# A change to a kernel

A Trainium2 kernel in Tile for eight cores. Each change is traced through the code before it is run; then its result is given, and at the end why.

## The inputs

From the reference program:

~~~python
D_MODEL = 1024
BATCH = 1
SEQ = 256
DEPTH = 2
HEAD_DIM = 64
RWKV_DIM = 3 * D_MODEL // 8
CONV_DIM = D_MODEL // 4
ATTN_DIM = D_MODEL - RWKV_DIM - CONV_DIM
RWKV_HEADS = RWKV_DIM // HEAD_DIM
CONV_GROUPS = CONV_DIM // HEAD_DIM
ATTN_HEADS = ATTN_DIM // HEAD_DIM
DECAY_LORA = 32
ICLR_LORA = 32
VRES_LORA = 16
GATE_LORA = 64
RWKV_IN = 3 * RWKV_DIM + DECAY_LORA + ICLR_LORA + GATE_LORA
CONV_IN = 3 * CONV_DIM
ATTN_IN = 3 * ATTN_DIM
N_IN = RWKV_IN + CONV_IN + ATTN_IN
CONV_WIDTH = 3
DILATED_PATTERNS = ((128, 1), (512, 4), (2048, 16))
ATTN_BLOCK = 128
DIL_SPAN = ATTN_BLOCK * 16
ROPE_THETA = 10000.0
D_FF = 3584
N_EXPERTS = 8
TOP_K = 2
MOE_BLOCK = 128
N_DENSE = (DEPTH + 1) // 2
N_MOE = DEPTH // 2
NORM_EPS = 1e-6
GN_EPS = 64e-5
kernel_name = 'hybrid_rwkv7_shortconv_dilatedattn_moe'
~~~

The reference program's inputs, by name, type and shape, before any split over the cores:

~~~text
x: bfloat16 [1, 256, 1024]
mix_norm: bfloat16 [2, 1024]
w_in: bfloat16 [2, 1024, 3200]
tshift_mu: bfloat16 [2, 1280]
vres_w_in: bfloat16 [1, 1024, 16]
vres_mu: bfloat16 [1, 16]
vres_v0: bfloat16 [1, 384]
vres_v2: bfloat16 [1, 16, 384]
decay_w0: bfloat16 [2, 384]
decay_w2: bfloat16 [2, 32, 384]
iclr_a0: bfloat16 [2, 384]
iclr_a2: bfloat16 [2, 32, 384]
gate_g2: bfloat16 [2, 64, 384]
k_k: bfloat16 [2, 384]
k_a: bfloat16 [2, 384]
r_k: bfloat16 [2, 6, 64]
ln_x_w: bfloat16 [2, 384]
ln_x_b: bfloat16 [2, 384]
conv_w: bfloat16 [2, 3, 256]
conv_out_norm: bfloat16 [2, 4, 64]
q_norm: bfloat16 [2, 64]
k_norm: bfloat16 [2, 64]
attn_out_norm: bfloat16 [2, 6, 64]
w_o: bfloat16 [2, 1024, 1024]
ffn_norm: bfloat16 [2, 1024]
dense_wg: bfloat16 [1, 1024, 3584]
dense_wu: bfloat16 [1, 1024, 3584]
dense_wd: bfloat16 [1, 3584, 1024]
router: bfloat16 [1, 1024, 8]
moe_wg: bfloat16 [1, 8, 1024, 3584]
moe_wu: bfloat16 [1, 8, 1024, 3584]
moe_wd: bfloat16 [1, 8, 3584, 1024]
~~~

## The kernel

This version passes the check below. Parts that the changes do not touch are left out, as marked.

~~~python
import numpy as np
from concourse import mybir, bass
BF = mybir.dt.bfloat16
F32 = mybir.dt.float32
FR = mybir.dt.float32r
F16 = mybir.dt.float16
ALU = mybir.AluOpType
AF = mybir.ActivationFunctionType
AX = mybir.AxisListType
GROUPS = [list(range(8))]
CHIP = ("core_a", "core_b", "hbm")
N1, N2 = 5, 9
def input_shard_spec():
    return {
        "w_o": (None, None, CHIP),
        "dense_wg": (None, None, CHIP),
        "dense_wu": (None, None, CHIP),
        "dense_wd": (None, CHIP, None),
        "moe_wg": (None, CHIP, None, None),
        "moe_wu": (None, CHIP, None, None),
        "moe_wd": (None, CHIP, None, None),
    }
def _tables():
# ... lines 24 to 42 left out
    f["sin"] = np.concatenate([-sn, sn], 2).reshape(128, 128)
    m["m2"] = np.concatenate([c > r, c >= r], 1)
    for b in (1, 2, 4, 8, 16, 32, 64):
        m["up%d" % b] = (r // (2 * b) == c // (2 * b)) & (c % (2 * b) >= b) & (r % (2 * b) < b)
# ... lines 47 to 55 left out
def kernel(tc, ins, outs):
    nc = tc.nc
    V, A, G, P, SY = nc.vector, nc.scalar, nc.gpsimd, nc.tensor, nc.sync
    tab, tab16, off, masks = _tables()
    import ml_dtypes
    tabd = nc.inline_tensor(tab)
    tabd16 = nc.inline_tensor(tab16)
    idd = nc.inline_tensor(np.eye(128, dtype=np.float32).astype(ml_dtypes.bfloat16))
    pm = np.zeros((8, 128, 40), np.float32)
    for c in range(8):
        pm[c, :, 0] = c < 6
        pm[c, :, 1] = c >= 6
        pm[c, :, 2] = c >= 2
        pm[c, :, 3] = c < 2
        pm[c, :, 4 + c] = 1
    pm[:, :, 16:24] = np.arange(8) * 256 + 1
    pm[:, :, 24:40] = np.arange(16)[None, None, :] * 128 + np.arange(128)[None, :, None] + 1
    pmd = nc.inline_tensor(pm)
    open_ = []
    def pool(**kw):
        ctx = tc.tile_pool(**kw)
        p = ctx.__enter__()
        open_.append(ctx)
        return p
    def close():
        open_.pop().__exit__(None, None, None)
    ps = pool(name="ps", bufs=5, space=bass.MemoryType.PSUM)
    cst = pool(name="cst", bufs=1)
    xch = pool(name="xch", bufs=1)
    m1 = pool(name="m1", bufs=N1)
    lwb = pool(name="lwb", bufs=1)
    wk = pool(name="wk", bufs=1)
    lwa = pool(name="lwa", bufs=1)
    grp = ["r"]
    def pst(shape=(128, 512), dt=F32):
        g = grp[0]
        return ps.tile(list(shape), dt, name="p" + g, tag=g, bufs=5 if g == "r" else 3)
    SHARE = {"EC": "EA", "sc": "SB", "pe": "EB", "peT": "qT", "BV": "e2", "rk": "lwt", "G10": "kk2", "G11": "tw", "XF0": "th",
             "XF1": "sg", "crb": "ai", "YC": "XX0", "YA": "XX1", "tcm": "q2", "asq": "qj", "xsq": "q1", "KBt": "Dg", "yn": "k2",
             "cy": "RB", "csq": "e1", "XA": "dv", "A2": "ta", "an": "KB", "RF": "G20", "gu": "qT", "gth": "G21", "yT0": "hs0", "yT1": "hs1", "yT2": "hs2", "yT3": "hs3", "ff0": "ae0", "ff1": "ae1", "xu": "gth"}
    def wt(name, shape, dt=F32, bufs=1):
        return wk.tile(shape, dt, name=name, tag=SHARE.get(name, name), bufs=bufs)
    def tt(out, a, b, op, eng=None):
        (eng or V).tensor_tensor(out=out, in0=a, in1=b, op=op)
    def mul(out, a, b, eng=None):
        tt(out, a, b, ALU.mult, eng)
    def add(out, a, b, eng=None):
        tt(out, a, b, ALU.add, eng)
    def sub(out, a, b, eng=None):
        tt(out, a, b, ALU.subtract, eng)
    def ts(out, a, s1, s2, o0, o1=None, eng=None):
        if o1 is None:
            (eng or V).tensor_scalar(out=out, in0=a, scalar1=s1, scalar2=None, op0=o0)
        else:
            (eng or V).tensor_scalar(out=out, in0=a, scalar1=s1, scalar2=s2, op0=o0, op1=o1)
    def stt(out, a, s, b, o0, o1):
        V.scalar_tensor_tensor(out=out, in0=a, scalar=s, in1=b, op0=o0, op1=o1)
    def act(out, a, f=AF.Copy, **kw):
        A.activation(out, a, f, **kw)
    def mm(out, l, r, start=True, stop=True):
        P.matmul(out, lhsT=l, rhs=r, start=start, stop=stop)
    def bc(ap, n):
        return ap[:, None, :].to_broadcast([ap.shape[0], n, ap.shape[1]])
    mhalf = cst.tile([128, 8], F32, name="mhalf")
    def rsq(t):
        n = int(np.prod(t.shape[1:]))
        h = mhalf[:t.shape[0], :n]
        if len(t.shape) == 3:
            h = h.rearrange("p (a b) -> p a b", a=t.shape[1])
        G.tensor_tensor(out=t[:], in0=t[:], in1=h, op=ALU.pow)
    ORD = {mybir.EngineType.PE, mybir.EngineType.Activation, mybir.EngineType.DVE, mybir.EngineType.Pool}
    ms = tc.manual_schedule(engines=ORD)
    ms.__enter__()
    wrm = cst.tile([128, 512], BF, name="wrm")
# ... lines 130 to 133 left out
    x0 = lwa.tile([128, 2, 1024], BF, name="x0")
    xsrc = ins["x"][0].rearrange("(t p) d -> p t d", p=128)
    SY.dma_start(out=x0[:], in_=xsrc)
    idb = cst.tile([128, 128], BF, name="idb")
    SY.dma_start(out=idb[:], in_=idd[:, :])
    stG = cst.tile([8, 128], BF, name="stG")
    SY.dma_start(out=stG[:], in_=ins["mix_norm"][0].rearrange("(k p) -> k p", p=128))
    stA = cst.tile([16, 128], BF, name="stA")
    stC = cst.tile([16, 128], BF, name="stC")
    lr = cst.tile([128, 2, 3, 64], BF, name="lr")
    V.memset(lr[:], 0.0)
    stB = cst.tile([64, 128], BF, name="stB")
# ... lines 146 to 153 left out
    lwx = lwb.tile([128, 8192], BF, name="lwx", tag="lwx")
    win = [lwa.tile([128, 8, 768], BF, name="win0"), lwx[:, 0:6144].rearrange("p (k n) -> p k n", k=8)]
    V.memset(win[1][:, :, 704:768], 0.0)
    def load_win(l):
        w = win[l]
        src = ins["w_in"][l].rearrange("(k p) n -> p k n", p=128)
        SY.dma_start(out=w[:, :, 192:320], in_=src[:, :, 1152:1280])
        for i in range(3):
            SY.dma_start(out=w[:, :, i * 64:(i + 1) * 64], in_=src[:, :, bass.ds(hr + i * 384, 64)])
        if l == 1:
            SY.dma_start(out=w[:, :, 704:720], in_=ins["vres_w_in"][0].rearrange("(k p) n -> p k n", p=128))
    def load_win2(l):
        w = win[l]
        src = ins["w_in"][l].rearrange("(k p) n -> p k n", p=128)
        for i in range(3):
            SY.dma_start(out=w[:, :, 512 + i * 64:512 + (i + 1) * 64], in_=src[:, :, bass.ds(ha + 2048 + i * 384, 64)])
        for i in range(3):
            SY.dma_start(out=w[:, :, 320 + i * 64:320 + (i + 1) * 64], in_=src[:, :, bass.ds(hc + 1280 + i * 256, 64)])
    load_win(0)
    rows, nrow = {}, {"A": 0, "B": 0, "C": 0}
    def prow(st, name, src, e, n=64, nr=2):
        r = nrow[st]
        nrow[st] += nr
        rows[name] = (st, r)
        t = {"A": stA, "B": stB, "C": stC}[st]
        if n == 128:
            e.dma_start(out=t[r:r + nr, :], in_=src)
        else:
            e.dma_start(out=t[r:r + nr, :].rearrange("r (h n) -> r h n", h=2)[:, :, :n], in_=src[:, None, :].to_broadcast([nr, 2, n]))
    _, Gpid, Ghr, Gha, Ghc = reg["G"]
    Ahr = reg["A"][2]
    T = cst.tile([128, tab.shape[1]], F32, name="tabs")
    T16 = cst.tile([128, tab16.shape[1]], BF, name="tabs16")
    NE = off["lm"][0]
# ... lines 188 to 192 left out
    lv = cst.tile([128, 64], BF, name="lv")
# ... lines 194 to 197 left out
        G.dma_start(out=lr[b:b + 32, :, 0, :], in_=l3("decay_w2")[:, :, bass.ds(Ghr, 64)])
        G.dma_start(out=lr[b + 32:b + 64, :, 1, :], in_=l3("iclr_a2")[:, :, bass.ds(Ghr, 64)])
        G.dma_start(out=lr[b:b + 64, :, 2, :], in_=l3("gate_g2")[:, :, bass.ds(Ghr, 64)])
# ... lines 201 to 205 left out
    qkn = cst.tile([128, 2, 2, 64], BF, name="qkn")
    for i, nm in enumerate(("q_norm", "k_norm")):
        SY.dma_start(out=qkn[:, :, i, :], in_=ins[nm][None, :, :].to_broadcast([128, 2, 64]))
    pmt = cst.tile([128, 40], F32, name="pmt")
    SY.dma_start(out=pmt[:], in_=pmd[bass.ds(pid, 1)].rearrange("o p c -> (o p) c"))
    xown = lwa.tile([128, 2, 128], BF, name="xown")
    SY.dma_start(out=xown[:], in_=xsrc[:, :, bass.ds(pid * 128, 128)])
# ... lines 213 to 223 left out
    wo = [lwa.tile([128, 2, 8, 128], BF, name="wo0"), lwx[:, 6144:8192].rearrange("p (u r n) -> p u r n", u=2, r=8)]
    def load_wo(l, us=(1, 0), after=None):
        s = ins["w_o"][l].rearrange("(u r p) n -> p u r n", u=2, r=8)
        for u in us:
            if after is not None:
                for h in (0, 64):
                    V.tensor_copy(wo[l][h:h + 1, u, 0, 0:1], after[h:h + 1])
            for h in range(2):
                SY.dma_start(out=wo[l][h * 64:h * 64 + 64, u], in_=s[:, u])
    load_wo(0)
    wgu = lwa.tile([128, 8, 2, 448], BF, name="wgu")
    SY.dma_start(out=wgu[:, :, 0, :], in_=ins["dense_wg"][0].rearrange("(k p) n -> p k n", p=128))
    SY.dma_start(out=wgu[:, :, 1, :], in_=ins["dense_wu"][0].rearrange("(k p) n -> p k n", p=128))
    wdn = lwa.tile([112, 4, 1024], BF, name="wdn")
# ... lines 238 to 241 left out
    rown = cst.tile([128, 8], BF, name="rown")
# ... lines 243 to 246 left out
    def mload(pl, cnt, after=None, at=None):
        for i in range(cnt):
# ... lines 249 to 253 left out
            else:
                t = pl.tile([128, 8, 512] if n != "d" else [128, 4, 1024], BF, name="mw", tag="mw")
            if after is not None and i == 0:
                V.tensor_copy(t[0:1, 0, 0:1], after[0:1])
            if n == "d":
# ... lines 259 to 264 left out
    def tb(k, a=0, b=None):
        o, n = off[k]
        return (T16 if k in masks else T)[:, o + a:o + (n if b is None else b)]
    ones = cst.tile([128, 128], F32, name="ones")
    V.memset(ones[:], 1.0)
    onesr = cst.tile([128, 128], FR, name="onesr")
    V.tensor_copy(onesr[:], ones[:])
    idr = cst.tile([128, 128], FR, name="idr")
    blk2 = cst.tile([128, 2], FR, name="blk2")
    onesb = cst.tile([128, 128], BF, name="onesb")
    V.memset(onesb[:], 1.0)
    vfirst = cst.tile([128, 128], F32, name="vfirst")
    cumt = cst.tile([128, 129], F32, name="cumt")
    V.memset(cumt[:], 0.0)
    pars, hps = {}, {}
    def prep(st):
        t, n = {"A": (stA, 16), "B": (stB, 64), "C": (stC, 16)}[st]
        pp = pst()
        mm(pp[:, :n], t[:, :], idb[:n, :n])
        par = cst.tile([128, n], F32, name="par" + st)
        V.tensor_copy(par[:], pp[:, :n])
        pars[st] = par
        hp = cst.tile([128, n], F32, name="hp" + st)
        ts(hp[:], par[:], 0.5, None, ALU.mult)
        hps[st] = hp
    def pc(nm, l):
        st, r = rows[nm]
        return pars[st][:, r + l:r + l + 1]
    def hpc(nm, l):
        st, r = rows[nm]
        return hps[st][:, r + l:r + l + 1]
    def warm(n, g="a"):
        o = grp[0]
        grp[0] = g
        p = pst()
        grp[0] = o
        for i in range(n):
            mm(p[:], wrm[:, 0:128], wrm[:])
    grp[0] = "a"
# ... lines 304 to 306 left out
    parG = cst.tile([128, 8], F32, name="parG")
    V.tensor_copy(parG[:], pp[:, :8])
    X0 = lwa.tile([128, 8, 2, 258], BF, name="X0")
    V.memset(X0[:, :, :, 0:2], 0.0)
    grp[0] = "r"
    pB0, pA0 = pst(), pst()
    ssq = wt("ssq0", [128, 2])
    sqj = lwa.tile([128, 2, 1024], BF, name="sqj")
    act(sqj[:, 0], x0[:, 0], AF.Square, accum_out=ssq[:, 0:1])
    for k in range(8):
        grp[0] = "r" if 3 <= k < 6 else "a"
# ... lines 318 to 322 left out
        act(X0[:, k, 0, 2:258], src, scale=g)
        stt(X0[:, k, 1, 2:258], src, g, X0[:, k, 0, 2:258], ALU.mult, ALU.subtract)
    act(sqj[:, 1], x0[:, 1], AF.Square, accum_out=ssq[:, 1:2])
    grp[0] = "r"
    def rstd_of(ssq_ap):
        rst = wt("rst", [128, 2], bufs=2)
        ts(rst[:], ssq_ap, 1.0 / 1024, 1e-6, ALU.mult, ALU.add)
        rsq(rst)
        return rst
    def ssq_recv(X):
        s = wt("ssqr", [128, 2], bufs=2)
        v = X[:, :, 258:262].bitcast(F32)
        V.tensor_reduce(out=s[:], in_=v.rearrange("p r t -> p t r"), axis=AX.X, op=ALU.add)
        return s
    def bcast_rstd(rst):
        D = wt("Dg", [128, 258], FR)
        act(D[:, 130:258], tb("id"), scale=rst[:, 1:2])
        ts(D[:, 0:130], tb("ish"), rst[:, 0:1], None, ALU.mult)
        p = pst()
        mm(p[:, 0:258], onesr[:], D[:])
        return p
    def gather(dst, src, view=lambda a: a):
        with tc.collective(replica_groups=GROUPS, shared_outs=[dst[:]], sems=1) as cc:
            (s,) = cc.sems
            cc.remote_dma_broadcast_einops(view(dst[:]), view(src[:]), remote_sem=s, repeat="R p f -> S p R f")
            cc.wait_inc(s, 16, acquire=[dst[:]])
    def a2a(dst, src):
        with tc.collective(replica_groups=GROUPS, shared_outs=[dst[:]], sems=1) as cc:
            (s,) = cc.sems
            cc.remote_dma_broadcast_einops(dst[:], src[:], remote_sem=s, rearrange="R p S f -> S p R f")
            cc.wait_inc(s, 16, acquire=[dst[:]])
    X1 = xch.tile([128, 8, 262], F16, name="X1")
    pay = xch.tile([128, 262], F16, name="pay")
    V.memset(pay[:, 0:2], 0.0)
    def xgather(srcs, xn, gcol, halves=False):
        sq = wt("xsq", [128, 256], FR)
        for t in range(2):
# ... lines 360 to 369 left out
    def mixers(l, rst):
        W = win[l]
        yp = xch.tile([128, 2, 128], F16, name="yp", tag="yp")
        EY = xch.tile([128, 8, 256], F16, name="EY", tag="EY")
        hs_ = [slice(0, 64), slice(64, 128)]
        nh = 1 if l else 2
        def xr(k, hl, a, n):
            return X1[:, k, a:a + n] if l else X0[:, k, hl, a:a + n]
        def proj(pt, cols, ks=range(8)):
            for k in ks:
                for hl in range(nh):
                    for i, col in enumerate(cols):
                        for c in range(2):
                            mm(pt[c * 64:c * 64 + 64, i * 130:i * 130 + 130], W[:, k, col:col + 64], xr(k, hl, c * 128, 130),
                               start=(k == 0 and hl == 0 and i == 0), stop=(k == 7 and hl == nh - 1 and i == len(cols) - 1))
        def proj_q(t):
            for k in range(8):
                for hl in range(nh):
                    mm(pq[:, t * 192:t * 192 + 192], xr(k, hl, 2 + t * 128, 128), W[:, k, 512:704], start=(k == 0 and hl == 0), stop=(k == 7 and hl == nh - 1))
        def evacE(pt, n, nm):
            E = wt("E" + nm, [128, n, 130])
            mul(E[:], pt[:, :n * 130].rearrange("p (n f) -> p n f", n=n), bc(RB[:], n))
            return E
        def shiftA(E, i, mu):
            Tm = wt("Tm", [128, 128], bufs=3)
            act(Tm[:], E[:, i, 1:129], scale=mu)
            return Tm
        def shiftV(E, i, omu, Tm, S):
            stt(S[:, i], E[:, i, 2:130], omu, Tm[:], ALU.mult, ALU.add)
        pB, pA = (pst(), pst()) if l else (pB0, pA0)
        colB = [192, 256]
# ... lines 401 to 408 left out
        else:
            proj(pB, colB)
            grp[0] = "a"
            pC = pst()
            grp[0] = "r"
            proj(pC, cC, range(0, 4))
        RB = wt("RB", [128, 130])
        pr = bcast_rstd(rst)
        act(RB[0:64], pr[0:64, 0:130])
        V.tensor_copy(RB[64:128], pr[64:128, 128:258])
        if l:
            proj(pA, [64, 0, 128])
            proj(pC, cC, range(4, 8))
        EB = evacE(pB, 2, "B")
        SB = wt("SB", [128, 3, 128])
        mB = [("mul1", l), ("mug", l)]
        TB = [shiftA(EB, i, pc(*mB[i])) for i in range(2)]
        for i in range(2):
            shiftV(EB, i, om(*mB[i]), TB[i], SB)
        th = wt("th", [128, 128])
        act(th[:], SB[:, 0], AF.Tanh)
        sg = wt("sg", [128, 128])
        act(sg[:], SB[:, 1], AF.Tanh, scale=0.5)
        if l == 0:
            grp[0] = "a"
# ... lines 434 to 441 left out
        def lin(out, i, rhs):
            for c in range(2):
                mm(out[hs_[c]], lrf[hs_[c], l, i, :], rhs[hs_[c]])
        pz = pst()
        lin(pz[:, 0:128], 0, th[:])
        lin(pz[:, 128:256], 1, SB[:, 0])
        if l == 0:
            grp[0] = "a"
            pC = pst()
            grp[0] = "r"
            proj(pC, cC, range(0, 4))
        EA = evacE(pA, 3, "A")
        SA = wt("SA", [128, 3, 128])
        K, R, Vv = SA[:, 0], SA[:, 1], SA[:, 2]
        TA = [shiftA(EA, 0, pc("muk", l))]
        if l:
# ... lines 458 to 460 left out
            proj_q(0)
        tw = wt("tw", [128, 128])
        act(tw[:], pz[:, 0:128], AF.Tanh, scale=0.5, bias=hpc("decay_w0", l))
        ta = wt("ta", [128, 128])
        act(ta[:], pz[:, 128:256], AF.Tanh, scale=0.5, bias=hpc("iclr_a0", l))
        shiftV(EA, 0, om("muk", l), TA[0], SA)
        c1 = -0.5 * float(np.exp(-0.5))
        lw = wt("lwt", [128, 128])
        ts(lw[:], tw[:], c1, c1, ALU.mult, ALU.add)
        V.tensor_tensor_scan(out=cumt[:, 1:129], data0=ones[:], data1=lw[:], initial=0.0, op0=ALU.mult, op1=ALU.add)
        nm = wt("nmid", [128, 1])
        ts(nm[:], cumt[:, 64:65], -1.0, None, ALU.mult)
        kk2 = wt("kk2", [128, 128], FR)
        act(kk2[:], K, AF.Square, scale=pc("k_k", l))
        e2 = wt("e2", [128, 128])
        act(e2[:], cumt[:, 1:129], AF.Exp, bias=cumt[:, 64:65], scale=-1.0)
        e1 = wt("e1", [128, 129])
        act(e1[:], cumt[:], AF.Exp, bias=nm[:])
        ai = wt("ai", [128, 128])
        ts(ai[:], ta[:], 0.5, 0.5, ALU.mult, ALU.add)
        ts(sg[:], sg[:], 0.5, 0.5, ALU.mult, ALU.add)
        mul(ai[:], ai[:], e2[:])
        KB = wt("KB", [128, 2, 128], FR)
        AR = wt("AR", [128, 2, 128], FR)
        stt(KB[:, 1], K, pc("k_k", l), ai[:], ALU.mult, ALU.mult)
        stt(AR[:, 0], K, nkk[:, l:l + 1], e1[:, 0:128], ALU.mult, ALU.mult)
        pn = pst()
        mm(pn[:, :2], kk2[:], blk2[:])
        if l:
            proj_q(1)
        else:
            proj(pC, cC, range(4, 8))
        pz2 = pst()
        lin(pz2[:, 0:128], 2, sg[:])
        p1s = [pst(), pst()]
        pw0 = pst()
        def keep0(*ns):
            for n in ns:
                mm(pw0[:, :n], wrm[:, 0:128], wrm[:, :n])
        if l:
            keep0(512, 512)
        for c in range(2):
            mm(p1s[c][:, 0:128], KB[hs_[c], 1], AR[hs_[c], 0])
        inv = wt("inv", [128, 2])
        ts(inv[:], pn[:, :2], 1e-24, None, ALU.max)
        V.reciprocal(inv[:], inv[:])
        TA.append(shiftA(EA, 1, pc("mur", l)))
        TA.append(shiftA(EA, 2, pc("muv", l)))
        Q = wt("Q", [128, 2, 3, 64])
        act(Q[:, 0], pq[:, 0:192].rearrange("p (n f) -> p n f", n=3), scale=rst[:, 0:1])
        act(Q[:, 1], pq[:, 192:384].rearrange("p (n f) -> p n f", n=3), scale=rst[:, 1:2])
        qj = wt("qj", [128, 64])
        qr = wt("qr", [128, 2, 2])
        for t in range(2):
            for q in range(2):
                act(qj[:], Q[:, t, q], AF.Square, accum_out=qr[:, t, q:q + 1])
        grp[0] = "a"
        if l:
            pV = pst()
            proj(pV, [704])
        grp[0] = "r"
        gl = wt("gl", [128, 128])
        act(gl[:], pz2[:, 0:128], scale=pmt[:, 0:1])
        em = wt("em", [128, 1])
        act(em[:], cumt[:, 64:65], AF.Exp)
        GA = [wt(f"GA{c}", [128, 128], F16) for c in range(2)]
        G1 = [wt(f"G1{c}", [128, 128], FR) for c in range(2)]
        MT = [wt(f"MT{c}", [128, 6, 128], F16) for c in range(2)]
        XX = [wt(f"XX{c}", [128, 2, 128], F16) for c in range(2)]
        XF = [wt(f"XF{c}", [128, 128], FR) for c in range(2)]
        for c in range(2):
            stt(GA[c][:], p1s[c][:, 0:128], inv[:, c:c + 1], tb("m2", 0, 128), ALU.mult, ALU.mult)
        for c in range(2):
            mul(XX[c][:, 1], GA[c][:], tb("up1"))
        for c in range(2):
            add(XX[c][:, 1], XX[c][:, 1], idh[:])
        for c in range(2):
            pt = pst([128, 128], F16)
            if c == 0:
                keep0(*((512, 512, 256) if l else (512, 512, 512, 512)))
            P.transpose(pt[:], XX[c][:, 1], idh[:])
            act(XX[c][:, 0], pt[:])
        keep0(384)
        for bi in range(2):
            for c in range(2):
                mul(MT[c][:, bi], GA[c][:], tb("up%d" % (2 << bi)))
        ts(qr[:], qr[:], 1.0 / 64, 1e-6, ALU.mult, ALU.add)
        k2 = wt("k2", [128, 128])
# ... lines 549 to 554 left out
        V.memset(vh[:, :, 0, 64:65], 1.0)
        V.memset(vh[:, :, 1, 64:65], 0.0)
        for t in range(2):
            mul(q2[:, t, :, 0:32], Q[:, t, 0:2, 32:64], rs_[:, l, :, t, 0:32], G)
            mul(q2[:, t, :, 32:64], Q[:, t, 0:2, 0:32], rs_[:, l, :, t, 32:64], G)
            mul(q1[:, t], Q[:, t, 0:2], rc[:, l, :, t, :], G)
        add(q1[:], q1[:], q2[:], G)
        rsq(qr)
        for t in range(2):
            ts(q1[:, t, 1], q1[:, t, 1], qr[:, t, 1:2], None, ALU.mult, eng=G)
        for bi in (4, 5):
            for c in range(2):
                mul(MT[c][:, bi], GA[c][:], tb("up%d" % (2 << bi)), G)
        if l == 0:
            VV = Vv
        else:
            EV = evacE(pV, 1, "V")
            Tv = wt("dv", [128, 128])
            ts(Tv[:], EV[:, 0, 1:129], pc("muvr", 0), None, ALU.mult)
            stt(SB[:, 2], EV[:, 0, 2:130], omvr[:], Tv[:], ALU.mult, ALU.add)
            sv = wt("sv", [128, 128])
            VV = wt("VVl", [128, 128])[:]
        tk = wt("tk", [128, 5, 64], FR)
        KBt = wt("KBt", [64, 2, 128])
        BV = wt("BV", [128, 128])
        rk = wt("rk", [128, 128], FR)
        G2 = [wt(f"G2{c}", [128, 2, 128], FR) for c in range(2)]
        W1 = [wt(f"W1{c}", [128, 64], FR) for c in range(2)]
        qT = wt("qT", [64, 2, 256])
        sc = wt("sc", [128, 384])
        mx = wt("mx", [128, 2])
        pe = wt("pe", [128, 384], F16)
        peT = wt("peT", [128, 3, 128], F16)
        cu = wt("cu", [128, 130])
        cy = wt("cy", [128, 128])
        EC = wt("EC", [128, 3, 130])
        tcm = wt("tcm", [128, 128])
        csq = wt("csq", [128, 128], FR)
        def fill(bi):
            if bi == 5:
                grp[0] = "a"
                pw = pst()
                grp[0] = "r"
                for c in range(2):
                    mm(pw[:, c * 64:c * 64 + 64], G2[c][:, 0], tk[:, c])
                held["w1"] = pw
        def extra(bi):
            if bi == 0:
                shiftV(EA, 1, om("mur", l), TA[1], SA)
                shiftV(EA, 2, om("muv", l), TA[2], SA)
                mul(k2[:], k2[:], K)
                mul(KB[:, 0], k2[:], e2[:])
                mul(AR[:, 1], R, e1[:, 1:129])
                for c in range(2):
                    mul(MT[c][:, 2], GA[c][:], tb("up8"))
                if l:
                    lin(pz2[:, 128:256], 3, SB[:, 2])
                    act(sv[:], pz2[:, 128:256], AF.Tanh, scale=0.5, bias=hpc("v0", 0))
                else:
                    act(idr[:], tb("id"))
            elif bi == 1:
                if l:
                    ts(sv[:], sv[:], 0.5, 0.5, ALU.mult, ALU.add)
                    dv = wt("dv", [128, 128])
                    sub(dv[:], vfirst[:], Vv)
                else:
                    grp[0] = "a"
                    prep("B")
                    grp[0] = "r"
                for c in range(2):
                    p2 = pst()
                    mm(p2[:, :256], KB[hs_[c], 0], AR[hs_[c]].rearrange("p a f -> p (a f)"))
                    mul(G2[c][:].rearrange("p a f -> p (a f)"), p2[:, :256], tb("m2"))
                for c in range(2):
                    mul(MT[c][:, 3], GA[c][:], tb("up16"))
                if l == 0:
                    late_prep1()
                else:
                    mul(dv[:], dv[:], sv[:])
                    add(VV, dv[:], Vv)
                mul(EC[:], pC[:, :390].rearrange("p (n f) -> p n f", n=3), bc(RB[:], 3))
                mul(cu[:], EC[:, 1], EC[:, 2], G)
                ts(cy[:], cu[:, 0:128], pc("cw0", l), None, ALU.mult, eng=G)
                for w in (1, 2):
                    ts(tcm[:], cu[:, w:w + 128], pc("cw%d" % w, l), None, ALU.mult, eng=G)
                    add(cy[:], cy[:], tcm[:], G)
                mul(cy[:], cy[:], EC[:, 0, 2:130], G)
                mul(csq[:], cy[:], cy[:], G)
                if l == 0:
                    G.tensor_copy(vfirst[:], Vv)
                for t in range(2):
                    G.tensor_copy(vh[:, t, 0, 0:64], Q[:, t, 2])
                    sub(vh[:, t, 1, 0:64], Q[:, t, 2], vh[:, t, 0, 0:64], G)
            elif bi == 2:
                grp[0] = "a"
                pqt = pst()
                grp[0] = "r"
                for q in range(2):
                    for t in range(2):
                        P.transpose(pqt[0:64, (q * 2 + t) * 128:(q * 2 + t + 1) * 128], q1[:, t, q], tb("id"))
                V.tensor_copy(qT[:], pqt[0:64, :].rearrange("p (q n) -> p q n", q=2))
                ts(KBt[:], KB[0:64], e1[0:64, 128:129], None, ALU.mult)
            elif bi == 3:
                grp[0] = "a"
                psc = pst()
                grp[0] = "r"
                mm(psc[:, 0:128], qT[:, 0, 0:128], qT[:, 1, 0:128])
                mm(psc[:, 128:384], qT[:, 0, 128:256], qT[:, 1, :])
                for t in range(2):
                    s = slice(t * 128, 128 + t * 256)
                    stt(sc[:, s], psc[:, s], qr[:, t, 0:1], tb("lm")[:, s], ALU.mult, ALU.add)
                    V.tensor_reduce(out=mx[:, t:t + 1], in_=sc[:, s], axis=AX.X, op=ALU.max)
                ts(mx[:], mx[:], -1.0, None, ALU.mult)
            elif bi == 4:
                grp[0] = "a"
                ptr = pst()
                P.transpose(ptr[:, 0:128], VV, tb("id"))
                for i in range(2):
                    P.transpose(ptr[:, 128 + i * 64:192 + i * 64], KBt[:, i], tb("id")[0:64, 0:64])
                P.transpose(ptr[:, 256:384], AR[:, 0].bitcast(F32), tb("id"))
                grp[0] = "r"
                V.tensor_copy(tk[:, 0:3], ptr[:, :192].rearrange("p (n f) -> p n f", n=3))
                ts(tk[:, 3], ptr[:, 192:256], inv[:, 0:1], None, ALU.mult)
                V.tensor_copy(tk[:, 4], ptr[:, 320:384])
                act(pe[:, 0:128], sc[:, 0:128], AF.Exp, bias=mx[:, 0:1])
            elif bi == 5:
                act(pe[:, 128:384], sc[:, 128:384], AF.Exp, bias=mx[:, 1:2])
                for c in range(2):
                    V.tensor_copy(W1[c][:], held["w1"][:, c * 64:c * 64 + 64])
                for c in range(2):
                    pgs1.append(pst())
                    mm(pgs1[c][:, :128], KB[hs_[c], 1], AR[hs_[c], 1])
        held, pgs1 = {}, []
        grp[0] = "a"
        pwm = pst()
        grp[0] = "r"
        def keep(n):
            mm(pwm[:, :n], wrm[:, 0:128], wrm[:, :n])
        for bi in range(6):
            pp1 = [pst(), pst()]
            pp2 = [pst(), pst()]
            tm = [wt(f"tm{c}", [128, 128], F16) for c in range(2)]
            lo = 0 if bi < 5 else 128
            for c in range(2):
                mm(pp1[c][:, :128], MT[c][:, bi], XX[c][:, 0])
                act(tm[c][:], pp1[c][:, :128])
            for c in range(2):
                mm(pp2[c][:, lo:256], idh[:], XX[c][:, lo // 128:2].rearrange("p a f -> p (a f)"), stop=False)
            fill(bi)
            if bi < 5:
                keep(192)
            for c in range(2):
                if lo == 0:
                    mm(pp2[c][:, 0:128], XX[c][:, 1], tm[c][:], start=False, stop=False)
                mm(pp2[c][:, 128:256], tm[c][:], XX[c][:, 1], start=False)
                if bi < 5:
                    act(XX[c][:].rearrange("p a f -> p (a f)"), pp2[c][:, 0:256])
                else:
                    act(XF[c][:], pp2[c][:, 128:256])
            extra(bi)
            if bi < 2:
                keep(256)
        grp[0] = "a"
        ppt = pst([128, 3, 128], F16)
        grp[0] = "r"
        pu = pst()
        mm(pu[:, :64], XF[0][:], W1[0][:])
        U0 = wt("U0", [128, 64], FR)
        V.tensor_copy(U0[:], pu[:, :64])
        stt(G1[0][:], pgs1[0][:, 0:128], inv[:, 0:1], tb("m2", 128, 256), ALU.mult, ALU.mult)
        pxa = pst()
        mm(pxa[:, :128], tk[:, 3:5].rearrange("p a f -> p (a f)"), XF[1][:])
        for i in range(3):
            P.transpose(ppt[:, i], pe[:, i * 128:(i + 1) * 128], idh[:])
        XA = wt("XA", [128, 128], FR)
        act(XA[64:128], pxa[64:128, :128])
        act(peT[:], ppt[:])
        pS = pst()
        mm(pS[:, :64], tk[:, 1:3].rearrange("p a f -> p (a f)"), tk[:, 0], stop=False)
        mm(pS[:, :64], tk[:, 2:4].rearrange("p a f -> p (a f)"), U0[:], start=False)
        S1 = wt("S1", [128, 64], FR)
        ts(S1[64:128], pS[64:128, :64], em[64:128], None, ALU.mult)
        pcs = pst()
        mm(pcs[:, :2], csq[:], blk2[:])
        arc = wt("arc", [128, 2])
        ts(arc[:], pcs[:, :2], 1.0 / 64, 1e-6, ALU.mult, ALU.add)
        rsq(arc)
        stt(G1[1][:], pgs1[1][:, 0:128], inv[:, 1:2], tb("m2", 128, 256), ALU.mult, ALU.mult)
        mul(rk[:], R, k2[:])
        grp[0] = "a"
        po = pst()
        for c in range(2):
            blks = [(0, 0)] if c == 0 else [(1, 0), (2, 1)]
            for bi, (blk_, jt) in enumerate(blks):
                for hl in range(2):
                    mm(po[:, c * 128:c * 128 + 65], peT[:, blk_], vh[:, jt, hl], start=(bi == 0 and hl == 0), stop=(bi == len(blks) - 1 and hl == 1))
        grp[0] = "r"
        pu1 = pst()
        mm(pu1[:, :64], XF[1][:], W1[1][:], stop=False)
        mm(pu1[:, :64], XA[64:128], S1[64:128], start=False)
        pys = [pst()]
        mm(pys[0][:, :64], G2[0][:, 1], tk[:, 0], stop=False)
        mm(pys[0][:, :64], G1[0][:], U0[:], start=False)
        ar = wt("ar", [128, 2])
        asq = wt("asq", [128, 64])
        dn = wt("dn", [128, 2])
        V.tensor_copy(dn[:], po[:, 64:256:128])
        stt(dn[:], dn[:], 1e-6, dn[:], ALU.mult, ALU.mult)
        U1 = wt("U1", [128, 64], FR)
        V.tensor_copy(U1[:], pu1[:, :64])
        for c in range(2):
            act(asq[:], po[:, c * 128:c * 128 + 64], AF.Square, scale=0.125, accum_out=ar[:, c:c + 1])
        pys.append(pst())
        o1 = pys[1][:, :64]
        mm(o1, G2[1][:, 1], tk[:, 1], stop=False)
        mm(o1, AR[64:128, 1], S1[64:128], start=False, stop=False)
        mm(o1, G1[1][:], U1[:], start=False)
        bst = wt("bst", [128, 2, 6])
        bag = wt("bag", [128, 2, 2])
        yr = wt("yr", [128, 2])
        yn = wt("yn", [128, 128], F16)
        crb = wt("crb", [128, 2, 64], FR)
        act(crb[:], arc[:, :, None].to_broadcast([128, 2, 64]))
        A2 = wt("A2", [128, 128])
        act(A2[:], gl[:], scale=pc("ln_x_w", l))
        add(ar[:], ar[:], dn[:])
        rsq(ar)
        for c in range(2):
            V.bn_stats(out=bst[:, c], in_=pys[c][:, :64])
            V.bn_aggr(out=bag[:, c], in_=bst[:, c])
        ts(yr[:], bag[:, :, 1], 64e-5, None, ALU.add)
        rsq(yr)
        pbn = pst()
        mm(pbn[:, :128], blkr[:, l], rk[:])
        grp[0] = "a"
        pcb = pst()
        grp[0] = "r"
        mm(pcb[:, :128], crb[:].rearrange("p a b -> p (a b)"), idr[:])
        warm(3)
        mul(BV[:], pbn[:, :128], VV)
        YC = wt("YC", [128, 128])
        stt(YC[:], cy[:], pc("cgain", l), pcb[:, :128], ALU.mult, ALU.mult)
        act(BV[:], BV[:], AF.Identity, bias=pc("ln_x_b", l))
        an = wt("an", [128, 128], F16)
        for c in range(2):
            act(an[:, c * 64:c * 64 + 64], po[:, c * 128:c * 128 + 64], scale=ar[:, c:c + 1])
        mul(BV[:], BV[:], gl[:])
        stt(BV[:], YC[:], pmt[:, 1:2], BV[:], ALU.mult, ALU.add)
        pat = pst([128, 128], F16)
        P.transpose(pat[:], an[:], idh[:])
        warm(1)
        for c in range(2):
            ts(yn[:, c * 64:c * 64 + 64], pys[c][:, :64], bag[:, c, 0:1], yr[:, c:c + 1], ALU.subtract, ALU.mult)
        pyt = pst([128, 128], F16)
        P.transpose(pyt[:], yn[:], idh[:])
        act(tcm[:], YC[:], scale=pmt[:, 3:4])
        YA = wt("YA", [128, 128])
        act(YA[:], pat[:], scale=agm[:, l:l + 1])
        add(yp[:, 1], YA[:], tcm[:])
        yo = wt("yo", [128, 128])
        mul(yo[:], pyt[:], A2[:])
        add(yp[:, 0], yo[:], BV[:])
        gather(EY, yp, lambda a: a if len(a.shape) == 3 and a.shape[1] == 8 else a.rearrange("p u n -> p (u n)"))
        if l == 0:
            grp[0] = "a"
            late_prep2()
            grp[0] = "r"
        xres = x2 if l else xs
        pws = [pst(), pst()]
        if l == 0:
            V.tensor_copy(wdn[0:1, 0, 0:1], yp[0:1, 0, 127:128])
            SY.dma_start(out=wdn[:], in_=ins["dense_wd"][0].rearrange("(j p) n -> p j n", p=112))
            warm(3)
        for c in range(2):
            mm(pws[c][:, :128], tb("id"), xres[:, c * 128:(c + 1) * 128], stop=False)
        warm(5 if l else 1)
        for u in range(2):
            for R_ in range(8):
                for c in range(2):
                    mm(pws[c][:, :128], wo[l][hs_[c], u, R_, :], EY[hs_[c], R_, u * 128:(u + 1) * 128], start=False, stop=(u == 1 and R_ == 7))
        return [p[:, :128] for p in pws]
    def om(nm, l):
        st, r = rows[nm]
        return omA[:, r + l:r + l + 1]
    def prepA2():
        V.tensor_copy(blk2[:], tb("blk")[:, 0:128:64])
        V.tensor_copy(lrf[:, :, 0:3], lr[:])
        r = rows["k_a"][1]
        ts(omk[:], hps["C"][:, r:r + 2], -1.0, 1.0, ALU.mult, ALU.add)
        r = rows["k_k"][1]
        ts(nkk[:], pars["C"][:, r:r + 2], -1.0, None, ALU.mult)
    omA = cst.tile([128, 16], F32, name="omA")
    idh = cst.tile([128, 128], F16, name="idh")
    lrf = cst.tile([128, 2, 4, 64], F32, name="lrf")
    rc = cst.tile([128, 2, 2, 2, 64], F32, name="rc")
    rs_ = cst.tile([128, 2, 2, 2, 64], F32, name="rsn")
    omk = cst.tile([128, 2], F32, name="omk")
    V.tensor_copy(idh[:], idb[:])
    nkk = cst.tile([128, 2], F32, name="nkk")
    omvr = cst.tile([128, 1], F32, name="omvr")
    blkr = cst.tile([128, 2, 128], FR, name="blkr")
    xs = cst.tile([128, 256], F32, name="xs0", tag="xs0")
    def rope_tables():
        for l in range(2):
            for q in range(2):
                g = bc(qkn[:, l, q], 2)
                cst_ = tb("cos").rearrange("p (t f) -> p t f", t=2)
                snt = tb("sin").rearrange("p (t f) -> p t f", t=2)
                mul(rc[:, l, q], cst_, g, G)
                mul(rs_[:, l, q, :, 0:32], snt[:, :, 0:32], g[:, :, 32:64], G)
                mul(rs_[:, l, q, :, 32:64], snt[:, :, 32:64], g[:, :, 0:32], G)
            ts(rc[:, l, 0], rc[:, l, 0], 0.125, None, ALU.mult, eng=G)
            ts(rs_[:, l, 0], rs_[:, l, 0], 0.125, None, ALU.mult, eng=G)
    def late_prep1():
        act(blkr[:, 0], tb("blk"), scale=pc("r_k", 0))
        r = rows["again"][1]
        act(agm[:], pars["B"][:, r:r + 2], scale=pmt[:, 2:3])
    agm = cst.tile([128, 2], F32, name="agm")
    def late_prep2():
        act(blkr[:, 1], tb("blk"), scale=pc("r_k", 1))
        ts(omvr[:], pc("muvr", 0), -1.0, 1.0, ALU.mult, ALU.add)
        V.tensor_copy(lrf[:, 1, 3], lv[:])
        pb = pst([128, 2, 128], BF)
        for t in range(2):
            P.transpose(pb[:, t, :], xown[:, t, :], idb[:])
        V.tensor_copy(xs[:], pb[:].rearrange("p t n -> p (t n)"))
    def pcw(nm, l):
        return pc(nm, l)
    def newx(name):
        return cst.tile([128, 256], F32, name=name, tag={"x3": "x1", "x3t": "xs0"}.get(name, name))
    x1, x2 = newx("x1"), newx("x2")
    rst = rstd_of(ssq[:])
    ms.__exit__(None, None, None)
    ALL = ORD | {mybir.EngineType.SP}
    ms = tc.manual_schedule(engines=ALL)
    ms.__enter__()
    pws = mixers(0, rst)
    xgather(pws, x1, pc("gf", 0))
    warm(6)
    ah = [xch.tile([112, 256], F16, name=f"ah{j}") for j in range(4)]
    snd = xch.tile([128, 8, 256], F16, name="snd", tag="snd")
    rcv = xch.tile([128, 8, 256], F16, name="rcv", tag="rcv")
    mload(m1, N1 - 1, after=pay[:, 261:262])
    s0 = ssq_recv(X1)
    rst = rstd_of(s0[:])
    RF = wt("RF", [128, 256])
    pgs = []
    def ffn_gu(j):
        grp[0] = "a"
        pg = pst()
        grp[0] = "r"
        for gu in range(2):
            for k in range(8):
                mm(pg[0:112, gu * 256:gu * 256 + 256], wgu[:, k, gu, j * 112:(j + 1) * 112], X1[:, k, 2:258], start=(k == 0), stop=(k == 7))
        pgs.append(pg)
    def ffn_a(j):
        g_ = wt("gu", [112, 2, 256])
        mul(g_[:], pgs[j][0:112, :].rearrange("p (g f) -> p g f", g=2), bc(RF[0:112], 2))
        th = wt("gth", [112, 256])
        act(th[:], g_[:, 0], AF.Tanh, scale=0.5)
        return g_, th
    def ffn_b(j, g_, th):
        stt(th[:], th[:], 1.0, g_[:, 0], ALU.add, ALU.mult)
        stt(ah[j][:], th[:], 0.5, g_[:, 1], ALU.mult, ALU.mult)
    def ffn_dn(j):
        for d in range(8):
            mm(dacc[d // 2][:, (d % 2) * 256:(d % 2) * 256 + 256], wdn[:, j, d * 128:(d + 1) * 128], ah[j][:], start=(j == 0 and d % 2 == 0), stop=(j == 3 and d % 2 == 1))
    ffn_gu(0)
    pr = bcast_rstd(rst)
# ... lines 924 to 942 left out
    def sum8(t, res):
        p = [pst(), pst()]
        for c in range(2):
            mm(p[c][:, :128], tb("id"), res[:, c * 128:(c + 1) * 128], stop=False)
        warm(5)
        for c in (1, 0):
            for r in range(8):
                mm(p[c][:, :128], idh[:], t[:, r, c * 128:(c + 1) * 128], start=False, stop=(r == 7))
        return [q[:, :128] for q in p]
    load_wo(1, (0,), snd[:, 7, 255:256])
# ... lines 953 to 956 left out
    close()
    m2 = pool(name="m2", bufs=N2)
    wk = pool(name="wk2", bufs=1)
    ms = tc.manual_schedule(engines=ALL)
    ms.__enter__()
    load_wo(1, (1,), pay[:, 261:262])
    mload(m2, N2 - 1)
    s1 = ssq_recv(X1)
    rst = rstd_of(s1[:])
    pws = mixers(1, rst)
    x3 = newx("x3")
    p3 = xch.tile([128, 292], F16, name="p3", tag="rcv")
    H3 = xch.tile([128, 8, 292], F16, name="H3", tag="snd")
# ... lines 970 to 984 left out
    grp[0] = "a"
    pgs = [pst() for _ in range(2)]
    grp[0] = "r"
# ... lines 988 to 1002 left out
    lwx2 = lwb.tile([128, 8192], BF, name="lwx2", tag="lwx")
    mload(None, 2, after=p3[:, 291:292], at=lwx2)
    mload(m1, 1)
    mload(m2, 1)
    lg = wt("lg", [128, 2, 9])
    V.tensor_reduce(out=lg[:], in_=H3[:, :, 256:292].bitcast(F32).rearrange("p r (t n) -> p t n r", t=2), axis=AX.X, op=ALU.add)
# ... lines 1009 to 1011 left out
    rst = wt("rst", [128, 2], bufs=2)
    ts(rst[:], lg[:, :, 8], 1.0 / 1024, 1e-6, ALU.mult, ALU.add)
    rsq(rst)
    for t in range(2):
        V.max(out=m8[:, t], in_=lg[:, t, 0:8])
    mul(oj[:], lg[:, :, 0:8], bc(pmt[:, 4:12], 2))
    V.tensor_reduce(out=own[:], in_=oj[:], axis=AX.X, op=ALU.add)
    selb = wt("selb", [128, 2], BF)
# ... lines 1020 to 1023 left out
    warm(2)
    mm(pp2[:, 0:2], tb("m2", 0, 128), selb[:])
    mm(pp2[:, 2:4], onesb[:], selb[:])
    warm(2)
# ... lines 1028 to 1033 left out
    NS = 256
# ... lines 1035 to 1047 left out
    G.tensor_tensor(out=d1[:], in0=eb[:], in1=d1[:], op=ALU.pow)
# ... lines 1049 to 1059 left out
    def side(j):
        if j == 1:
            tt(sall[:], lg[:, :, 0:8], m8[:, :, 1:2].to_broadcast([128, 2, 8]), ALU.is_ge)
            ts(d1[:, :, 8:9], d1[:, :, 8:9], 1.0, None, ALU.add)
            V.reciprocal(rin[:], d1[:, :, 8])
            mul(oj[:], d1[:, :, 0:8], bc(pmt[:, 4:12], 2))
            V.tensor_reduce(out=gr[:], in_=oj[:], axis=AX.X, op=ALU.add)
            mul(gr[:], gr[:], rin[:])
            V.reciprocal(rin[:], rst[:])
            mul(grh[:], gr[:], rin[:])
        elif j == 3:
            held["p"] = pst()
            f = sall[:].rearrange("p t e -> p (t e)")
            mm(held["p"][:, 0:16], tb("m2", 0, 128), f)
            mm(held["p"][:, 16:32], onesb[:], f)
        elif j == 4:
            p = held["p"]
            add(slot[:], p[:, 0:16].rearrange("p (t e) -> p t e", t=2), bc(pmt[:, 16:24], 2))
            add(slot[:, 1], slot[:, 1], p[:, 16:24])
            mul(slot[:], slot[:], sall[:])
# ... lines 1080 to 1082 left out
            for i in range(2):
                V.tensor_copy(s12b[:, i], s12[:, i, :, None].to_broadcast([128, 2, 128]))
        elif j == 8:
            p = pst()
            for i in range(2):
# ... lines 1088 to 1094 left out
            V.tensor_copy(gsl[:], p[:, 0:2])
        elif 10 <= j <= 25 and j % 3 == 1:
            rows_of(j // 3 - 3)
    def rows_of(q):
        h = wt("hit", [128, 256], BF, bufs=2)
        ts(h[:], sb12[:, 0], pmt[:, 24 + q:25 + q], None, ALU.is_equal)
        stt(Ge[:, q], sb12[:, 1], pmt[:, 24 + q:25 + q], h[:], ALU.is_equal, ALU.add)
    hs = [wt(f"hs{i}", [128, 2, NS], BF) for i in range(4)]
    for k2_ in range(4):
# ... lines 1104 to 1116 left out
    def dmm(out, l_, r_, start, stop):
        P.matmul(out.shape_from_register(sr), lhsT=l_, rhs=r_.shape_from_register(sr), start=start, stop=stop)
    ae = [wt(f"ae{q}", [128, 4, NS], BF) for q in range(7)]
    grp[0] = "a"
    pgs.append(pst())
    grp[0] = "r"
# ... lines 1123 to 1126 left out
    for j in range(28):
        if j in (4, 8):
            mload(m1, 2)
        if j == 12:
            mload(m2, 1)
        pg = pgs[j % 4]
        for gu in range(2):
            for k in range(8):
                dmm(pg[:, gu * 256:gu * 256 + NS], blocks["gu"[gu], j // 4][:, k, (j % 4) * 128:(j % 4 + 1) * 128], hs[k // 2][:, k % 2], k == 0, k == 7)
        th = wt("mth", [128, NS], bufs=3)
        act(th[:], pg[:, 0:NS], AF.Silu)
        mul(ae[j // 4][:, j % 4], th[:], pg[:, 256:256 + NS])
        side(j)
        if 8 <= j < 24 and j % 4 == 0:
            ya.append(pst())
            V.memset(ya[-1][:], 0.0)
    for j in range(28):
        for d in range(8):
            dmm(ya[d // 2][:, (d % 2) * 256:(d % 2) * 256 + NS], blocks["d", j // 4][:, j % 4, d * 128:(d + 1) * 128], ae[j // 4][:, j % 4], j == 0 and d % 2 == 0, j == 27 and d % 2 == 1)
    for q in range(6, 16):
        rows_of(q)
# ... lines 1148 to 1154 left out
    grp[0] = "a"
    pts = [pst([128, 4, 128], BF) for _ in range(3)]
    grp[0] = "r"
    pts.append(pst([128, 4, 128], BF))
    snb = xch.tile([128, 8, 256], BF, name="snb", tag="snd")
    rcb = xch.tile([128, 8, 256], BF, name="rcb", tag="rcv")
# ... lines 1161 to 1168 left out
    for t in range(2):
        mm(pf[t][:, :128], tb("id"), x3t[:, t * 128:(t + 1) * 128], stop=False)
    warm(10)
    for t in (1, 0):
        for q in range(16):
            mm(pf[t][:, :128], Ge[:, q, t * 128:(t + 1) * 128], rcb[:, q // 2, (q % 2) * 128:(q % 2) * 128 + 128], start=False, stop=(q == 15))
    fo = wt("fo", [128, 256], BF)
    act(fo[:, 128:256], pf[1][:, :128])
    V.tensor_copy(fo[:, 0:128], pf[0][:, :128])
    fe = xch.tile([128, 8, 256], BF, name="fe", tag="snd")
# ... lines 1179 to 1189 left out
~~~

## The check

Each version is built for the chip and then run in the instruction-level simulator with its race detector on. The run must end, and the outputs must be finite and agree with the reference within bounds. A version can fail by a data race, a semaphore race, a deadlock, NaN or inf, wrong values, a read of memory that it has not written, or a refusal by the build. The simulator fills memory that was never written with NaN and refuses most reads of bytes that still belong to an earlier tile. Tile gives a tile its slot at its first write; tiles of one tag take their slots in the order in which the code first writes them, while other ready work may be reordered; a deadlock over slots is found when the kernel is built.

## Change 1, to the kernel above

~~~diff
--- before.py
+++ after.py
@@ -90,7 +90,7 @@
     def pst(shape=(128, 512), dt=F32):
         g = grp[0]
         return ps.tile(list(shape), dt, name="p" + g, tag=g, bufs=5 if g == "r" else 3)
-    SHARE = {"EC": "EA", "sc": "SB", "pe": "EB", "peT": "qT", "BV": "e2", "rk": "lwt", "G10": "kk2", "G11": "tw", "XF0": "th",
+    SHARE = {"EC": "EB", "EC0": "yo", "sc": "SB", "pe": "EB", "peT": "qT", "BV": "e2", "rk": "lwt", "G10": "kk2", "G11": "tw", "XF0": "th",
              "XF1": "sg", "crb": "ai", "YC": "XX0", "YA": "XX1", "tcm": "q2", "asq": "qj", "xsq": "q1", "KBt": "Dg", "yn": "k2",
              "cy": "RB", "csq": "e1", "XA": "dv", "A2": "ta", "an": "KB", "RF": "G20", "gu": "qT", "gth": "G21", "yT0": "hs0", "yT1": "hs1", "yT2": "hs2", "yT3": "hs3", "ff0": "ae0", "ff1": "ae1", "xu": "gth"}
     def wt(name, shape, dt=F32, bufs=1):
@@ -504,6 +504,10 @@
         inv = wt("inv", [128, 2])
         ts(inv[:], pn[:, :2], 1e-24, None, ALU.max)
         V.reciprocal(inv[:], inv[:])
+        EC0 = wt("EC0", [128, 128])
+        EC = wt("EC", [128, 2, 130])
+        mul(EC0[:], pC[:, 2:130], RB[:, 2:130])
+        mul(EC[:], pC[:, 130:390].rearrange("p (n f) -> p n f", n=2), bc(RB[:], 2))
         TA.append(shiftA(EA, 1, pc("mur", l)))
         TA.append(shiftA(EA, 2, pc("muv", l)))
         Q = wt("Q", [128, 2, 3, 64])
@@ -587,7 +591,6 @@
         peT = wt("peT", [128, 3, 128], F16)
         cu = wt("cu", [128, 130])
         cy = wt("cy", [128, 128])
-        EC = wt("EC", [128, 3, 130])
         tcm = wt("tcm", [128, 128])
         csq = wt("csq", [128, 128], FR)
         def fill(bi):
@@ -621,10 +624,13 @@
                     grp[0] = "a"
                     prep("B")
                     grp[0] = "r"
+                grp[0] = "a"
+                p2 = pst()
+                grp[0] = "r"
                 for c in range(2):
-                    p2 = pst()
-                    mm(p2[:, :256], KB[hs_[c], 0], AR[hs_[c]].rearrange("p a f -> p (a f)"))
-                    mul(G2[c][:].rearrange("p a f -> p (a f)"), p2[:, :256], tb("m2"))
+                    mm(p2[:, c * 256:c * 256 + 256], KB[hs_[c], 0], AR[hs_[c]].rearrange("p a f -> p (a f)"))
+                for c in range(2):
+                    mul(G2[c][:].rearrange("p a f -> p (a f)"), p2[:, c * 256:c * 256 + 256], tb("m2"))
                 for c in range(2):
                     mul(MT[c][:, 3], GA[c][:], tb("up16"))
                 if l == 0:
@@ -632,13 +638,12 @@
                 else:
                     mul(dv[:], dv[:], sv[:])
                     add(VV, dv[:], Vv)
-                mul(EC[:], pC[:, :390].rearrange("p (n f) -> p n f", n=3), bc(RB[:], 3))
-                mul(cu[:], EC[:, 1], EC[:, 2], G)
+                mul(cu[:], EC[:, 0], EC[:, 1], G)
                 ts(cy[:], cu[:, 0:128], pc("cw0", l), None, ALU.mult, eng=G)
                 for w in (1, 2):
                     ts(tcm[:], cu[:, w:w + 128], pc("cw%d" % w, l), None, ALU.mult, eng=G)
                     add(cy[:], cy[:], tcm[:], G)
-                mul(cy[:], cy[:], EC[:, 0, 2:130], G)
+                mul(cy[:], cy[:], EC0[:], G)
                 mul(csq[:], cy[:], cy[:], G)
                 if l == 0:
                     G.tensor_copy(vfirst[:], Vv)
@@ -676,8 +681,8 @@
                 V.tensor_copy(tk[:, 0:3], ptr[:, :192].rearrange("p (n f) -> p n f", n=3))
                 ts(tk[:, 3], ptr[:, 192:256], inv[:, 0:1], None, ALU.mult)
                 V.tensor_copy(tk[:, 4], ptr[:, 320:384])
+            elif bi == 5:
                 act(pe[:, 0:128], sc[:, 0:128], AF.Exp, bias=mx[:, 0:1])
-            elif bi == 5:
                 act(pe[:, 128:384], sc[:, 128:384], AF.Exp, bias=mx[:, 1:2])
                 for c in range(2):
                     V.tensor_copy(W1[c][:], held["w1"][:, c * 64:c * 64 + 64])
@@ -712,7 +717,7 @@
                 else:
                     act(XF[c][:], pp2[c][:, 128:256])
             extra(bi)
-            if bi < 2:
+            if bi == 1 or (bi == 0 and l == 0):
                 keep(256)
         grp[0] = "a"
         ppt = pst([128, 3, 128], F16)
@@ -741,6 +746,9 @@
         rsq(arc)
         stt(G1[1][:], pgs1[1][:, 0:128], inv[:, 1:2], tb("m2", 128, 256), ALU.mult, ALU.mult)
         mul(rk[:], R, k2[:])
+        pu1 = pst()
+        mm(pu1[:, :64], XF[1][:], W1[1][:], stop=False)
+        mm(pu1[:, :64], XA[64:128], S1[64:128], start=False)
         grp[0] = "a"
         po = pst()
         for c in range(2):
@@ -749,9 +757,6 @@
                 for hl in range(2):
                     mm(po[:, c * 128:c * 128 + 65], peT[:, blk_], vh[:, jt, hl], start=(bi == 0 and hl == 0), stop=(bi == len(blks) - 1 and hl == 1))
         grp[0] = "r"
-        pu1 = pst()
-        mm(pu1[:, :64], XF[1][:], W1[1][:], stop=False)
-        mm(pu1[:, :64], XA[64:128], S1[64:128], start=False)
         pys = [pst()]
         mm(pys[0][:, :64], G2[0][:, 1], tk[:, 0], stop=False)
         mm(pys[0][:, :64], G1[0][:], U0[:], start=False)
@@ -798,19 +803,19 @@
         an = wt("an", [128, 128], F16)
         for c in range(2):
             act(an[:, c * 64:c * 64 + 64], po[:, c * 128:c * 128 + 64], scale=ar[:, c:c + 1])
-        mul(BV[:], BV[:], gl[:])
-        stt(BV[:], YC[:], pmt[:, 1:2], BV[:], ALU.mult, ALU.add)
         pat = pst([128, 128], F16)
         P.transpose(pat[:], an[:], idh[:])
         warm(1)
         for c in range(2):
             ts(yn[:, c * 64:c * 64 + 64], pys[c][:, :64], bag[:, c, 0:1], yr[:, c:c + 1], ALU.subtract, ALU.mult)
+        mul(BV[:], BV[:], gl[:])
+        stt(BV[:], YC[:], pmt[:, 1:2], BV[:], ALU.mult, ALU.add)
         pyt = pst([128, 128], F16)
         P.transpose(pyt[:], yn[:], idh[:])
         act(tcm[:], YC[:], scale=pmt[:, 3:4])
         YA = wt("YA", [128, 128])
         act(YA[:], pat[:], scale=agm[:, l:l + 1])
-        add(yp[:, 1], YA[:], tcm[:])
+        add(yp[:, 1], YA[:], tcm[:], G)
         yo = wt("yo", [128, 128])
         mul(yo[:], pyt[:], A2[:])
         add(yp[:, 0], yo[:], BV[:])
~~~

### Trace

1. Hunks in order.
 - SHARE: `EC` moves from tag `EA` to `EB`; new `EC0` goes to tag `yo`.
 - `EC0` [128,128] and `EC` [128,2,130] are written after the reciprocal of `inv`, from `pC` and `RB`; the old [128,3,130] declaration goes.
 - extra(1): the two `p2` tiles of tag `r` become one `p2` of tag `a`, columns 0:256 and 256:512.
 - extra(1): `cu` and `cy` read the new `EC` and `EC0`.
 - `pe[:, 0:128]` moves from bi 4 to bi 5.
 - `keep(256)` after extra(0) stays only for l == 0.
 - `pu1` and its two matmuls move ahead of `po`.
 - The two `BV` operations move behind `yn`; the `yp[:, 1]` add goes to GpSimd.

2. Does tag `EB` hold its three tiles in order? First writes come as EB (`evacE(pB, 2, "B")`, 2*130*4 = 1040 bytes), then EC (1040), then pe (384*2 = 768). EB's readers are the `shiftA` activations and the `shiftV` calls into SB, all earlier in the code than EC. EC's readers are the one `mul(cu[:], EC[:, 0], EC[:, 1], G)` at bi 1. The first write of pe is now at bi 5. Every wait points backwards in program order, so the tag gives no cycle and the size does not grow.

3. Does `yo` collide with `EC0`? Both are [128,128] F32. EC0's last read is `mul(cy[:], cy[:], EC0[:], G)` at bi 1; `yo` is written near the end by `mul(yo[:], pyt[:], A2[:])`, which waits for that release. Layer 1 uses `wk2`. Closed.

4. Is pC complete when EC0 reads it? For l = 0 `proj(pC, cC, range(4, 8))` follows `pn`, ahead of the new lines; for l = 1 it follows `proj(pA, [64, 0, 128])`. Values: the old `EC[:, 0, 2:130]` was pC columns 2:130 times RB[2:130], which EC0 reproduces. Old EC 1 and 2 were columns 130:260 and 260:390, now EC 0 and 1. Each VectorE multiply has one PSUM input, legal. `cy` shares tag `RB`; the last RB read for l = 1 is `evacE(pV, 1, "V")`, ahead of the loop, and cy first writes at bi 1. Indices and lifetimes agree.

5. Does the extra `a` tile starve its three slots? The printed `a` tiles around the loop are pC, pV for l = 1, pwm, the pp of `prep("B")` for l = 0, p2, pqt, psc, ptr, pw, ppt. The allocation of pq lies in omitted lines. pC now frees at the hoisted EC. At bi 1 with l = 0 pwm, pp and p2 make 3; pq's reads into Q and pC's reads precede. pqt at bi 2 needs one slot: pp freed by its copies in `prep`, p2 by the two G2 multiplies. pwm lasts to `keep(192)` at bi 4. A rotating scheme would make pqt wait for pwm, but slots come from a free pool; and the old l = 0 order pwm, pp, pqt, psc would already have met that. No slot deadlock shows.

6. What do the two matmuls into the joint p2 do? For c = 0: `mm(p2[:, 0:256], KB[hs_[0], 0], AR[hs_[0]]...)`, contraction on partitions 0:64, 128 output columns of the array, N = 256. For c = 1: `KB[hs_[1], 0]` and `AR[hs_[1]]`, contraction on 64:128, output p2[:, 256:512]. A [128,512] F32 tile is 2048 bytes per partition, exactly one bank, so both outputs fall in one bank and in all four quadrants.

7. Do the accumulate bits break it? Both calls have start and stop true. The second clears the bank's bits, but the first is not continued, so its data stay. The values would be right if the writes were ordered.

8. Are the writes ordered or concurrent? Operands starting at partition 0 and at partition 64 put these on different row tiles. The Trainium skill's page on TensorE states that matmuls on distinct row groups run concurrently, starts a few ns apart. Its PSUM page states that different row tiles cannot access the same PSUM bank at the same time, that software must synchronise them, and that two such writes into one bank × quadrant raised `PSUM_COLLISION`; disjoint columns do not help, because protection is by bank and quadrant. Tile gives two TensorE instructions on one tile queue order only and excepts exactly this case.

9. Does anything stand between the two? The new loop is `for c in range(2): mm(p2[:, c * 256:...` with no instruction between. The old loop took a fresh `p2 = pst()` each c, hence a separate bank, and its multiply went between in the code. 256 columns stream for over 100 ns, so overlap is wide. `keep` and `fill` come elsewhere.

10. Is this the same shape as other printed code, making the suspicion empty? `lin` uses rows hs_[c] but writes `out[hs_[c]]`, so different quadrants. `p1s`, `pgs1` and `pws` take one tile per c. In `pu1`, a K = 128 matmul mixes with one on rows 64:128, whose rows overlap, so they cannot run side by side. In `ptr` the KBt transposes sit on rows 0:64 beside full K = 128 ones, overlapping too. So the joint p2 is the only pair of disjoint row tiles on one bank and the same quadrants. The finding stands.

11. Remaining moves. pe at bi 5 reads sc and mx from bi 3; the ppt transposes come afterwards. Dropping a `keep` removes only a dummy product. `pu1` reads XF[1], W1[1], XA and S1, all written before its new place, and the order of `r` tiles is unchanged since po is tag `a`. BV after yn touches neither yn nor pys; `mul(yo...)` and `add(yp[:, 0], ...)` still follow. YA, tcm and yp are SBUF, so the GpSimd add is legal, and `gather` reads yp with a tracked dependency.

12. Weighing: slots, values and operand legality close. What remains is two TensorE writes from row tiles 0 and 64 into one bank over all quadrants, unordered and adjacent, in every layer at bi 1. It is expected to be reported as a PSUM bank conflict the first time layer 0 reaches extra(1). The remaining doubt is whether the detector models row-tile concurrency.

Verdict before the run: it fails with a data race (chance of passing: 17 in 100).

### Result

The version failed with a data race.

~~~text
concourse.bass_interp.WorkerRaceCondition: Worker process crashed during simulation: 1 (exit code 1), 2 (exit code 1), 3 (exit code 1), 4 (exit code 1), 5 (exit code 1), 6 (exit code 1), 7 (exit code 1), 8 (exit code 1)
Worker 1 raised bass_rust.PsumBankConflict: PSUM bank conflict (core 0): PE WRITE(pa_860) and the earlier PE WRITE(pa_860) both use PSUM bank 2, partitions 0-31, and nothing orders them: the earlier instruction is PE instruction #699 and engine PE is only synchronized with PE instructions through #682. PSUM collision: two Tensor Engine matmuls from different row tiles (stationary operands at SBUF partitions 0 and 64, tiling mode 64x128) write the same PSUM bank quadrant (partitions 0-127 and 0-127) without ordering. The PE array runs different row tiles of one tiling mode concurrently; on trn2 [cut]
Prior Instruction I-861 :  PE Matmult wait:S[DVE_88]>=73 out=[dt.float32@pa_860_set:[[512, 128], [1, 256]]] in=[dt.float32r@AR_635_set:[[256, 64], [1, 256]], dt.float32r@KB_634_set:[[256, 64], [1, 128]]] start_tensor_calc=True stop_tensor_calc=True tile_size=(64, 128) tile_position=(0, 0)  layer=timed_kernel
Current Instruction I-862 :  PE Matmult out=[dt.float32@pa_860_set+256:[[512, 128], [1, 256]]] in=[dt.float32r@AR_635_set+16384:[[256, 64], [1, 256]], dt.float32r@KB_634_set+16384:[[256, 64], [1, 128]]] start_tensor_calc=True stop_tensor_calc=True tile_size=(64, 128) tile_position=(64, 0)  update:S[PE_88]+=2 layer=timed_kernel
Prior Instruction Traceback:
File "kernel.py", line 896, in kernel
pws = mixers(0, rst)
File "kernel.py", line 719, in mixers
extra(bi)
File "kernel.py", line 631, in extra
mm(p2[:, c * 256:c * 256 + 256], KB[hs_[c], 0], AR[hs_[c]].rearrange("p a f -> p (a f)"))
~~~

## Trying a fix

Step 8 found this fault, with steps 6 and 9: I-861 and I-862 are the c = 0 and c = 1 matmuls into `pa_860`, bank 2, from row tiles 0 and 64. The message is cut after "on trn2". Each needs its own bank; no other printed pair of disjoint row tiles shares a bank and quadrants.

~~~diff
--- before.py
+++ after.py
@@ -626,10 +626,10 @@
                     grp[0] = "r"
                 grp[0] = "a"
-                p2 = pst()
+                p2 = [pst(), pst()]
                 grp[0] = "r"
                 for c in range(2):
-                    mm(p2[:, c * 256:c * 256 + 256], KB[hs_[c], 0], AR[hs_[c]].rearrange("p a f -> p (a f)"))
+                    mm(p2[c][:, :256], KB[hs_[c], 0], AR[hs_[c]].rearrange("p a f -> p (a f)"))
                 for c in range(2):
-                    mul(G2[c][:].rearrange("p a f -> p (a f)"), p2[:, c * 256:c * 256 + 256], tb("m2"))
+                    mul(G2[c][:].rearrange("p a f -> p (a f)"), p2[c][:, :256], tb("m2"))
                 for c in range(2):
                     mul(MT[c][:, 3], GA[c][:], tb("up16"))
~~~

Two live tiles never share a bank, so the row tiles no longer meet, and both stay off tag `r`. The new risk is tag `a`: `pwm` and the two `p2` tiles fill its three slots. For l = 0 the second must wait for the copy out of `pp` in `prep("B")`, which precedes it; `pC` was read at the hoisted `EC`. `pqt` waits only for the `G2` multiplies. A fault hidden later in the change is the remaining doubt. Chance of passing: 88 in 100.

The patched version passed the check.

The run confirms separate banks: both `p2` tiles, and so the slot count of tag `a`, passed the build and the check, though nothing was run on a chip. The patch cures the fault and adds no order between the two matmuls. It gives up the joint tile and takes one more slot of tag `a`; the multiplies still come after both matmuls, and the other hunks stay, none tested alone. The sentence that each matmul needs its own bank was too strict: one bank would also do if the second write waited for the first to complete.

## Why change 1 failed

The deciding rule is in the Trainium skill's PSUM page: different row tiles of one tiling mode must not write one bank × quadrant without ordering, and queue order on TensorE does not supply it. Before the change, a fresh `p2 = pst()` for each c kept the two outputs in separate banks. A chip would be harmed: that page measured error 1004 for such pairs at 4 or more fp32 columns per matmul, and these have 256.

The trace in hindsight. Steps 6, 8 and 9 decided it, and they hold.

The result settles the doubt in step 12: the detector does model row-tile concurrency, and it fired in `mixers(0, rst)` inside `extra`, as forecast. The slot reasoning of step 5 rested partly on left-out lines, since the allocation of `pq` is not printed; the failing version did reach simulation, so the build found no slot deadlock, nor did it in the patched version with one more tile on tag `a`. Step 10's claim of a sole pair covers printed lines only. The patched version passed, so the check found no second fault behind the first.

To carry over. When matmuls that had a PSUM tile each are merged into one bank, compare the start partitions of their operands: disjoint row tiles of one tiling mode writing the same quadrants need ordering or separate banks, even with disjoint columns and adjacent issue on TensorE.
